# A change to a kernel

A Trainium2 kernel in raw Bass. Each change is traced through the code before it is run; then its result is given, and at the end why.

## The inputs

From the reference program:

~~~python
D_MODEL = 1024
BATCH = 1
SEQ = 256
DEPTH = 2
CHUNK = 64
N_MIXERS = 2
N_ATTN_LAYERS = (DEPTH + 1) // 2
N_REC_LAYERS = DEPTH // 2
N_HEADS = 16
HEAD_DIM = D_MODEL // N_HEADS
LEFT_CHUNKS = 8
BAND_CHUNKS = LEFT_CHUNKS + 1
BAND = BAND_CHUNKS * CHUNK
MAX_REL_DIST = 128
N_REL = 2 * MAX_REL_DIST + 1
NEG_INF = -1e30
D_RNN = D_MODEL
N_RG_BLOCKS = 8
RG_BLOCK = D_RNN // N_RG_BLOCKS
CONV_WIDTH = 4
RG_C = 8.0
D_FF = 4 * D_MODEL
RMS_EPS = 1e-6
N_A = DEPTH // 2
N_B = DEPTH - N_A
PLE_DIM = 256
RWKV_HEAD = 64
RWKV_HEADS = D_MODEL // RWKV_HEAD
DECAY_LORA = 64
ICLR_LORA = 64
GN_EPS = 64e-5
DIFF_HEAD = 64
DIFF_HEADS = D_MODEL // (2 * DIFF_HEAD)
ROPE_DIMS = DIFF_HEAD // 4
ROPE_THETA = 500000.0
Q_BLOCK = 128
NORM_EPS = 1e-6
SUBLN_EPS = 1e-5
_drawn_inputs = setup_inputs
def setup_inputs(seed=0):
    out = dict(first_inputs(seed))
    for name, value in second_inputs(seed + 1).items():
        if name != "x":
            out[name + "_2"] = value
    return out
def setup_inputs(seed=0):
    import zlib
    import numpy as np
    out = dict(_drawn_inputs(seed))
    spreads = {}
    factors = {'rec_b_ga': 8.0,
     'rec_b_gx': 8.0,
     'norm_post_2': 3.445,
     'a_lnx_g_2': 4.387,
     'a_lnx_b_2': 3.594,
     'kv_norm_2': 4.99,
     'b_subln_2': 6.981,
     'ple_norm_2': 3.707}
    for name, (base, spread) in spreads.items():
        noise = np.random.default_rng([zlib.crc32(name.encode()), seed]).standard_normal(out[name].shape)
        drawn = base * np.exp(spread * noise) if base else spread * noise
        out[name] = jnp.asarray(drawn.astype(out[name].dtype))
    for name, factor in factors.items():
        out[name] = (out[name] * factor).astype(out[name].dtype)
    return out
~~~

## The kernel

This version passes the check below. Parts that the changes do not touch are left out, as marked.

~~~python
from contextlib import ExitStack
import numpy as np
import concourse.bass as bass
from concourse import mybir
ALU = mybir.AluOpType
ACT = mybir.ActivationFunctionType
F32 = mybir.dt.float32
F32R = mybir.dt.float32r
AX = mybir.AxisListType
P = 128
SEQ, D = 256, 1024
NT, KT = SEQ // P, D // P
HALF = 512
HEADS, HD = 16, 64
EPS = 1e-6
PIECE = 1024
# ... lines 17 to 23 stand in the diff
    SPLITS.append(SPLITS[-1] + (_m // 4 not in PLAIN))
COLS = ["norm_mix0", "norm_mix1", "norm_mlp0", "norm_mlp1", "b_in_x", "b_in_y", "conv_w0", "conv_w1", "conv_w2",
        "conv_w3", "conv_b", "b_ga", "b_gx", "a_param", "norm_pre0", "norm_pre1", "kv_norm",
        "mu0", "mu1", "mu2", "mu3", "mu4", "mu5"]
ROWS = ["b_o", "norm_final", "w0", "a0", "k_k", "k_a", "r_k", "lnx_g", "lnx_b", "norm_post0", "ple_norm0",
# ... lines 29 to 62 left out
def build(nc, x, w, cols, rows, consts, relt, lora1, lora2, pT, lam, out):
    with ExitStack() as ctx:
        def sb(name, shape):
            return ctx.enter_context(nc.sbuf_tensor(name, shape, F32))
        def sem(name):
            return ctx.enter_context(nc.semaphore(name))
# ... lines 69 to 73 left out
        arena = sb("arena", [P, ARENA])
        arena_base = nc.sbuf_base - 4 * ARENA
        col = sb("col", [P, len(COLS), KT])
        row = sb("row", [P, 5, D])
        con = sb("con", [P, N_CONSTS])
        small = sb("small", [P, 1024])
        psum = ctx.enter_context(nc.psum_tensor("psum", [P, 8, HALF], F32))
# ... lines 81 to 92 left out
        def view(off, *dims):
            n = int(np.prod(dims))
            assert off + n <= ARENA, (off, dims)
            return shaped(arena[:, off:off + n], dims)
# ... lines 97 to 103 left out
        def read(v):
            return v.bitcast(F32)
# ... lines 106 to 112 left out
        S = 2048
        high_r = place_r("high_r", 12 * S, RING * PIECE)
        piece_landed = [sem(f"piece_landed{i}") for i in range(RING)]
        high_made, low_made, piece_used = sem("high_made"), sem("low_made"), sem("piece_used")
        x_landed = sem("x_landed")
        par_landed, con_landed = sem("par_landed"), sem("con_landed")
        row_landed = [sem(f"row_landed{i}") for i in range(5)]
# ... lines 120 to 144 left out
        def pe_transposes(pe, inst, src, ready=None):
            for b in range(4):
                if ready is not None:
                    ready(b)
                g = 4 * inst + b
                if PREVIOUS[g] is not None:
                    bank_out(pe, PREVIOUS[g])
                for j in range(2):
                    for t in range(NT):
                        ins = nc.tensor.transpose(psum[:, BANK_OF[g], (2 * j + t) * P:(2 * j + t + 1) * P],
                                                  src[:, t, (2 * b + j) * P:(2 * b + j + 1) * P], ident)
                ins.then_inc(tp_filled, 1)
# ... lines 157 to 165 left out
        def evacuate_pair(eng, inst, i, dst, b):
# ... lines 167 to 169 left out
            if i % 2 == 0:
                nc.scalar.copy(dd, filling(g)).then_inc(tp_act, 1)
# ... lines 172 to 225 left out
        qkv_act, qkv_dve = sem("qkv_act"), sem("qkv_dve")
        sc_done, sc_read, mx_ready, exp_done, pt_filled, pt_copied, pv_done, o_ready = (
            sem(n) for n in ("sc_done", "sc_read", "mx_ready", "exp_done", "pt_filled", "pt_copied", "pv_done", "o_ready"))
        bias_ready = [sem(f"bias_ready{i}") for i in range(2)]
        z_relu, zz_ready, z_high, z_low = sem("z_relu"), sem("zz_ready"), sem("z_high"), sem("z_low")
        mask_set = sem("mask_set")
        x_read, y_read, xc_ready, gates_read, og_high, og_low = (
            sem(n) for n in ("x_read", "y_read", "xc_ready", "gates_read", "og_high", "og_low"))
        xn_ready, pad_zero, decay_ready, decay_part, m2_ready, m_ready, g_ready = (
            sem(n) for n in ("xn_ready", "pad_zero", "decay_ready", "decay_part", "m2_ready", "m_ready", "g_ready"))
        lor_landed, lam_landed = sem("lor_landed"), sem("lam_landed")
        mix_ready, lora_filled, lora_out, lora2_filled, lora2_read, sig_ready, cum_filled, cum_prev, decays, last_filled, last_read = (
            sem(n) for n in ("mix_ready", "lora_filled", "lora_out", "lora2_filled", "lora2_read", "sig_ready",
                             "cum_filled", "cum_prev", "decays", "last_filled", "last_read"))
# ... lines 240 to 252 stand in the diff
                             "o_root", "od_ready", "o_taken", "rd_ready", "b_scaled"))
        lam_done = sem("lam_done")
        qn, kn, vn = (view(i * S, NT, D) for i in (0, 1, 2))
        qT, kT = view(3 * S, KT, SEQ), view(4 * S, KT, SEQ)
        on = view(5 * S, NT, D)
        bias = view(6 * S, HEADS, 384)
# ... lines 259 to 261 left out
        XH, XL, XBH, XBL = (shaped(place_r(name, at * S, S), (KT, SEQ)) for name, at in
                            (("x_high", 10), ("x_low", 11), ("xb_high", 6), ("xb_low", 7)))
        xT2, xTb2 = (XH, XL), (XBH, XBL)
# ... lines 265 to 269 left out
        QKV = [(qn, 0), (kn, 0), (vn, 0), (qn, 1), (kn, 1), (vn, 1)]
        QKV_BANK = [0, 2, 0, 2, 0, 0]
        O_BANK = [2, 3, 0, 1]
# ... lines 273 to 282 left out
        def piece_ready(pe, m):
            if m // 4 in PLAIN:
                pe.wait_ge(piece_landed[m % RING], 16 * (m // RING + 1))
            else:
                pe.wait_ge(low_made, SPLITS[m] + 1)
# ... lines 288 to 291 left out
        def pe_piece(pe, n, i, bank, lhs):
            m = 4 * n + i
            for t in range(NT):
                tt = slice(t * P, (t + 1) * P)
                for j in range(2):
                    k = 2 * i + j
                    if n in PLAIN:
                        pairs = ((lhs[:, k, tt], raw(m, 2, HALF)[:, j, :]),)
                    else:
                        pairs = parts([x_[:, k, tt] for x_ in lhs], (high(m, 2, HALF)[:, j, :], low(m, 2, HALF)[:, j, :]))
                    for q, (a, b) in enumerate(pairs):
                        ins = nc.tensor.matmul(psum[:, bank + t, :], a, b, start=(k == 0 and q == 0),
                                               stop=(k == KT - 1 and q == len(pairs) - 1))
            ins.then_inc(piece_used, 1)
        def pe_chunk(pe, n, c, lhs, banks_free, ready=None):
            for i in range(4):
                piece_ready(pe, 4 * n + i)
                if ready is not None:
                    ready(i)
                if i == 0 and banks_free is not None:
                    banks_free(pe, c)
                pe_piece(pe, n, i, 2 * (c % 2), lhs)
# ... lines 314 to 316 left out
        def pe_feature_tile(pe, m, out, ready=None):
            piece_ready(pe, m)
            for k in range(KT):
                if ready is not None and k % 2 == 0:
                    ready(k // 2)
                for q, (a, b) in enumerate(parts((high(m, KT, P)[:, k, :], low(m, KT, P)[:, k, :]), [x_[:, k, :] for x_ in xT2])):
                    ins = nc.tensor.matmul(out, a, b, start=(k == 0 and q == 0), stop=(k == KT - 1 and q == 2))
            ins.then_inc(piece_used, 1)
        xn = view(0, NT, D)
        xb = view(2 * S, KT, SEQ + 3)
        yg, xc, rg, ig, aa, th, bb_, hs = (view(i * S, KT, SEQ) for i in (4, 5, 6, 7, 8, 9, 0, 1))
        og = xc
        sp8, nsp8 = little(KT), little(KT)
        spt = [little(KT) for _ in range(5)]
        vN, kap, bet, kN = (view(i * S, NT, D) for i in (0, 1, 2, 3))
        Pd, Pi, Pp, aN, rN = (view(i * S, NT, D) for i in (4, 5, 6, 7, 8))
        gN, tmp1, tmp2, sg = view(9 * S, NT, D), view(9 * S, NT, D), view(10 * S, NT, D), view(11 * S, NT, D)
        yN = rN
        KR = view(4 * S, KT, 2, SEQ)
        bT, khT = view(6 * S, KT, SEQ), view(7 * S, KT, SEQ)
        xTs = view(XT, KT, SEQ + 1)
        dT = view(14 * S, KT, SEQ)
        xm = [view(13 * S, KT, SEQ), view(12 * S, KT, SEQ)]
        xn5 = view(4 * S, NT, D)
        lora2_sb = view(8 * S, 2, D)
        lora1_sb = view(9 * S, 2, KT, 64)
        lt = view(10 * S, 2, SEQ)
        WORK = 23040
        MN = view(10 * S, KT, 5, 64)
        M_OF, N_OF = {1: 3, 2: 0}, {0: 1, 1: 4, 2: 2}
        GR = 8
        U = [view(WORK + 4096 * b, GR, 5, HD) for b in range(2)]
# ... lines 349 to 356 stand in the diff
        pc = little(32).rearrange("p (f g) -> p f g", f=KT)
        nrm = [[little(16).rearrange("p (t h) -> p t h", t=NT) for _ in range(2)] for _ in range(2)]
        mu_y, vr_y, rt_y, rs_y = (little(32).rearrange("p (t h) -> p t h", t=NT) for _ in range(4))
        eN, ge = view(4 * S, NT, D), view(5 * S, NT, D)
        pss = [little(4).rearrange("p (c t) -> p c t", c=2) for _ in range(4)]
        posted = view(6 * S, NT, D)
# ... lines 363 to 367 left out
        DVE_AT = {s_: i for i, s_ in enumerate(["x0", "x1", 1, 2, 3, 4, 5, 6, 7, 8, 9, 10, 11])}
        ACT_AT = {s_: i for i, s_ in enumerate([2, 3, 4, 6, 8, 10, 11])}
        PE_AT = {s_: i for i, s_ in enumerate(["x0", "x1"] + list(range(1, 12)))}
        GROUPS = 2
        def slot(fi, hh, t):
            return 4 * hh + 2 * fi + t
        def core_wait(eng, sems, table, pp, b, step):
            eng.wait_ge(sems[b], pp * len(table) + table[step] + 1)
# ... lines 376 to 403 left out
        def project_act(act, c):
            dst, half = QKV[c]
# ... lines 406 to 408 left out
        def project_dve(dve, c):
            dst, half = QKV[c]
# ... lines 411 to 413 left out
        def attention_act(act, split_until):
            for hh in range(HEADS + 1):
# ... lines 416 to 428 left out
                if hh >= 1:
# ... lines 430 to 433 left out
                    nc.scalar.copy(sbuf_pt[:, g % 2, :], psum[:, 6 + g % 2, 0:384]).then_inc(pt_copied, 1)
        def mlp_act(act, m, split_until):
            for c in range(8):
                for b in range(2):
# ... lines 438 to 446 left out
                    nc.scalar.activation(zh[:, c % 2, u, :], zr[:, u, :], ACT.Square).then_inc(z_high, 1)
            split_until(min(w2_piece(m, 7, 3) + 1 + AHEAD, 4 * W_RKVG))
        def head_outputs(dve, settle, g):
# ... lines 450 to 453 left out
            src = psum[:, O_BANK[g], :].rearrange("p (h t d) -> p h t d", t=NT, d=HD)
            nc.vector.tensor_tensor(dst, src, rsum[:, 4 * g:4 * g + 4, :].unsqueeze(3).broadcast_to([P, 4, NT, HD]),
                                    ALU.mult).then_inc(o_ready, 1)
        def mlp_dve(dve, settle, m, i):
# ... lines 458 to 472 left out
            for t in range(NT):
                for c in range(2):
                    part = h[:, t, c * HALF:(c + 1) * HALF]
# ... lines 476 to 478 left out
                ins.then_inc(h_tile0 if t == 0 else h_ready, 1)
# ... lines 480 to 505 left out
        def _(sp):
# ... lines 507 to 509 left out
            for m in range(4 * W_TILES):
                if m in (8, 12):
                    half = slice(8 * (m == 12), 8 * (m == 12) + 8)
                    sp.dma_start(bias[:, half, :], relt[:, half, :]).then_inc(bias_ready[m == 12], 16)
# ... lines 514 to 523 left out
        def _(pool):
            made = [0]
            def low_until(until):
                for m in range(made[0], until):
                    if m // 4 not in PLAIN:
                        pool.wait_ge(high_made, SPLITS[m] + 1)
                        cuts = 1 if m // 4 in MLP_TILES else 2
                        for cut in range(cuts):
                            part = slice(cut * PIECE // cuts, (cut + 1) * PIECE // cuts)
                            ins = nc.gpsimd.tensor_tensor(low(m)[:, part], raw(m)[:, part], read(high(m))[:, part], ALU.subtract)
                        ins.then_inc(low_made, 1)
                made[0] = until
            def load_row(r):
                pool.dma_start(row[:, r % 5, :], bass.AP(rows.tensor, r * D, [[0, P], [1, D]])).then_inc(row_landed[r % 5], 16)
# ... lines 538 to 549 left out
            pool.wait_ge(hg_ready, 2)
# ... lines 551 to 555 left out
            for j in range(2):
                hl = slice(j * HALF, (j + 1) * HALF)
                pool.wait_ge(kk_unit, j + 1)
                nc.gpsimd.tensor_tensor(bet[:, :, hl], kap[:, :, hl], aN[:, :, hl], ALU.mult).then_inc(pool_step, 1)
                pool.wait_ge(pool_step, 1 + 2 * j)
                nc.gpsimd.tensor_tensor(bet[:, :, hl], bet[:, :, hl], Pi[:, :, hl], ALU.mult).then_inc(pool_step, 1)
# ... lines 562 to 567 left out
            pool.wait_ge(proj_act, 4)
            pool.wait_ge(bonus, 2)
            nc.gpsimd.tensor_tensor(bonus_v.rearrange("p t (h d) -> p t h d", d=HD), vN.rearrange("p t (h d) -> p t h d", d=HD),
                                    bon.unsqueeze(3).broadcast_to([P, NT, HEADS, HD]), ALU.mult).then_inc(bv_ready, 1)
            for pp in range(GROUPS):
                for b in range(2):
# ... lines 574 to 588 stand in the diff
            pool.wait_ge(con_landed, 16)
            cosb = C("cos").rearrange("p (t f) -> p t f", t=NT).unsqueeze(2).broadcast_to([P, NT, 8, 8])
            sinb = C("sin").rearrange("p (t f) -> p t f", t=NT).unsqueeze(2).broadcast_to([P, NT, 8, 8])
            made_steps = [4]
# ... lines 593 to 612 left out
            def gate_rows(j):
                sl = ROWS.index("subln")
                pool.wait_ge(kv_act, 7 + j)
                pool.wait_ge(row_landed[sl % 5], 16 * (sl // 5 + 1))
# ... lines 617 to 629 left out
        def _(act):
            engines["act"] = act
            steps = [0]
            def settle(ins):
                steps[0] += 1
                ins.then_inc(act_step, 1)
                act.wait_ge(act_step, steps[0])
            def moments(i, src=h, tiles_ready=None):
# ... lines 638 to 643 left out
                nc.scalar.activation(root[:, 2 * i:2 * i + 2], var[:, 2 * i:2 * i + 2], ACT.Sqrt).then_inc(stat_root, 1)
            made = [0]
            LAST = 4 * W_TILES
            def split_until(until):
                for m in range(made[0], min(until, LAST)):
                    if m // 4 not in PLAIN:
                        act.wait_ge(piece_landed[m % RING], 16 * (m // RING + 1))
                        if m >= RING:
                            used_piece(act, m - RING)
                        nc.scalar.copy(high(m), raw(m)).then_inc(high_made, 1)
                made[0] = max(made[0], until)
            def split_for(n):
                split_until(4 * n + 4 + AHEAD)
# ... lines 657 to 695 left out
            for q in range(2):
# ... lines 697 to 702 left out
                nc.scalar.activation(bb_[:, u, :], aa[:, u, :], ACT.Square).then_inc(g_ready, 1)
            for q in range(2):
                act.wait_ge(m2_ready, q + 1)
                nc.scalar.activation(th[:, 4 * q:4 * q + 4, :], th[:, 4 * q:4 * q + 4, :], ACT.Sqrt).then_inc(m_ready, 1)
            for i in range(4):
# ... lines 708 to 714 left out
                if i >= 2:
# ... lines 716 to 718 left out
                    nc.scalar.copy(XBH[:, u, :], og[:, u, :]).then_inc(og_high, 1)
# ... lines 720 to 725 left out
            for i, src in ((4, h), (5, hg)):
                for t in range(NT):
                    if i == 4:
                        act.wait_ge(*((h_tile0, 2), (h_ready, 4))[t])
                    else:
                        act.wait_ge(hg_ready, t + 1)
# ... lines 732 to 734 left out
            for i in (4, 5):
                act.wait_ge(stat_var, i + 1)
                nc.scalar.activation(root[:, 2 * i:2 * i + 2], var[:, 2 * i:2 * i + 2], ACT.Sqrt).then_inc(stat_root, 1)
# ... lines 738 to 741 left out
            def projected(c, dst):
                used(act, W_RKVG + c)
                nc.scalar.copy(dst[:, :, (c % 2) * HALF:(c % 2 + 1) * HALF], pair_out(c)).then_inc(proj_act, 1)
            def key_norm(j):
                hl = slice(j * HALF, (j + 1) * HALF)
                act.wait_ge(kk_raw, j + 1)
                nc.scalar.activation(tmp1[:, :, hl], kap[:, :, hl], ACT.Square).then_inc(kk_sq, 1)
                act.wait_ge(kk_var, j + 1)
                nc.scalar.activation(nrm[j][1], nrm[j][0], ACT.Sqrt).then_inc(kk_root, 1)
# ... lines 751 to 754 left out
            nc.scalar.copy(lt[0:64, 1, :], psum[0:64, 5, 0:SEQ]).then_inc(lora_out, 1)
            projected(1, kN)
            act.wait_ge(lora2_read, 1)
            nc.scalar.activation(sg, sg, ACT.Sigmoid).then_inc(sig_ready, 1)
# ... lines 759 to 769 left out
            act.wait_ge(last_filled, 1)
            nc.scalar.copy(pc.rearrange("p f g -> p (f g)"), psum[:, 4, 0:32]).then_inc(last_read, 1)
            key_norm(1)
# ... lines 773 to 780 stand in the diff
                        eight = lambda k: psum[:, B + k, :].rearrange("p (q n) -> p q n", q=GR)
                        if s_ == 2:
                            act.wait_ge(core_pool[b], pp + 1)
                            nc.scalar.copy(U[b][:, :, 1, :], eight(1))
                            ins = nc.scalar.copy(U[b][:, :, 3, :], eight(3))
                        elif s_ == 3:
# ... lines 787 to 795 left out
                        else:
                            nc.scalar.copy(MN[:, f0:f0 + 2, 0:3, :].rearrange("p f g i -> p f (g i)"),
                                           psum[:, B + 2, 0:384].rearrange("p (f n) -> p f n", f=2))
                            ins = nc.scalar.copy(yN[:, :, 2 * f0 * HD:(2 * f0 + 4) * HD],
                                                 psum[:, B, :].rearrange("p (t n) -> p t n", t=NT))
# ... lines 801 to 818 stand in the diff
            def square_half(src, c, t, e):
                nc.scalar.activation(view(8 * S, NT, D)[:, t, c * HALF:(c + 1) * HALF], src, ACT.Square,
                                     accum_out=pss[e][:, c, t:t + 1]).then_inc(part_sq, 1)
            def out_norm(i, first, e_n):
                for c in range(2):
                    split_for(first + c)
# ... lines 825 to 870 left out
            def heads_square(g):
                act.wait_ge(pv_done, HEADS + 4 * g + 4)
                dst = oD2[:, :, g * HALF:(g + 1) * HALF].rearrange("p t (h d) -> p h t d", d=P)
                src = psum[:, 2:4, :].rearrange("p b (h t d) -> p (b h) t d", h=2, t=NT)
                nc.scalar.activation(dst, src, ACT.Square).then_inc(o_sq, 1)
            def heads_root(g):
                act.wait_ge(o_var, g + 1)
                u = slice(4 * g, 4 * g + 4)
                nc.scalar.activation(rt_y[:, :, u], vr_y[:, :, u], ACT.Sqrt).then_inc(o_root, 1)
            for hh in range(HEADS + 2):
# ... lines 881 to 897 left out
                if hh < HEADS:
                    act.wait_ge(mx_ready, HEADS + hh + 1)
# ... lines 900 to 909 left out
                if hh >= 3 and hh % 2 == 1:
                    g = (hh - 3) // 2
                    act.wait_ge(pt_filled, HEADS + g + 1)
# ... lines 913 to 921 left out
        def _(dve):
            engines["dve"] = dve
            steps = [0]
            def settle(ins):
                steps[0] += 1
                ins.then_inc(dve_step, 1)
                dve.wait_ge(dve_step, steps[0])
# ... lines 929 to 935 left out
            def residual(first, chunks=2):
                for c in range(chunks):
                    used(dve, first + c)
                    for t in range(NT):
                        part = h[:, t, c * HALF:(c + 1) * HALF]
# ... lines 941 to 996 left out
            def row_of(name):
                r = ROWS.index(name)
                dve.wait_ge(row_landed[r % 5], 16 * (r // 5 + 1))
                return row[:, r % 5, :]
# ... lines 1001 to 1009 left out
            for i in range(4):
# ... lines 1011 to 1017 left out
                for tap in range(4):
                    wc = c8(f"conv_w{tap}")
                    for j in range(2):
                        f = 2 * i + j
                        src, o = xb[:, f, tap:tap + SEQ], xc[:, f, :]
# ... lines 1023 to 1060 left out
            for t in range(NT):
                nc.vector.tensor_tensor(hg[:, t, :], h[:, t, :], nf, ALU.mult).then_inc(hg_ready, 1)
# ... lines 1063 to 1067 left out
            nc.vector.tensor_scalar(var[:, 10:12], r45, 1.0 / D, EPS, ALU.mult, ALU.add).then_inc(stat_var, 1)
            dve.wait_ge(stat_root, 6)
            nc.vector.reciprocal(r5, root[:, 10:12]).then_inc(rstd_ready, 1)
# ... lines 1071 to 1103 left out
            for i, (dst, name) in enumerate(((sg, "w0"), (aN, "a0"))):
                r_ = row_of(name)
                dve.wait_ge(lora2_filled, i + 1)
                nc.vector.tensor_tensor(dst, four_banks, r_.unsqueeze(1).broadcast_to([P, NT, D]), ALU.add).then_inc(lora2_read, 1)
                if i == 0:
                    mix(4)
            def previous_sums():
                dve.wait_ge(cum_filled, 1)
                nc.vector.tensor_tensor(Pp, four_banks, sg, ALU.subtract).then_inc(cum_prev, 1)
            for j in range(2):
# ... lines 1114 to 1117 left out
                dve.wait_ge(proj_act, j + 1)
                nc.vector.tensor_tensor(kap[:, :, hl], kN[:, :, hl], over(row_of("k_k")), ALU.mult).then_inc(kk_raw, 1)
# ... lines 1120 to 1135 left out
            for j in range(2):
# ... lines 1137 to 1143 left out
                nc.vector.tensor_tensor(tmp1[:, :, hl], pr, kN[:, :, hl], ALU.mult).then_inc(proj_dve, 1)
                dve.wait_ge(proj_dve, j + 1)
                settle(nc.vector.tensor_tensor(tmp1[:, :, hl], tmp1[:, :, hl],
                                               row_of("r_k")[:, hl].unsqueeze(1).broadcast_to([P, NT, HALF]), ALU.mult))
                nc.vector.tensor_reduce(bon[:, :, 8 * j:8 * j + 8], heads(tmp1), AX.X, ALU.add).then_inc(bonus, 1)
            mix(5)
# ... lines 1150 to 1159 stand in the diff
                        if isinstance(s_, str):
                            fi = int(s_[1])
                            mk = C("mask_x").unsqueeze(1).broadcast_to([P, NT, 4 * HD])
                            for hh in range(2):
# ... lines 1164 to 1167 left out
                        elif s_ == 1:
                            src = psum[:, B:B + 4:2, 0:256].rearrange("p h (q n) -> p h q n", q=4)
# ... lines 1170 to 1174 left out
                        elif s_ == 3:
                            dve.wait_ge(core_pool[b], pp + 1)
# ... lines 1177 to 1188 left out
                        else:
                            nc.vector.tensor_copy(MN[:, f0:f0 + 2, 3:5, :].rearrange("p f g i -> p f (g i)"),
                                                  psum[:, B + 3, 0:256].rearrange("p (f n) -> p f n", f=2))
                            for c, src in enumerate((psum[:, B + 1, 0:256], psum[:, B + 3, 256:512])):
                                for fi in range(2):
                                    part = KR[:, f0 + fi, 1, :].rearrange("p (t c n) -> p t c n", t=NT, c=2)[:, :, c, :]
# ... lines 1195 to 1238 stand in the diff
                settle(nc.vector.tensor_tensor(ss[:, rows2], pss[e][:, 0, :], pss[e][:, 1, :], ALU.add))
                nc.vector.tensor_scalar(var[:, rows2], ss[:, rows2], 1.0 / D, EPS, ALU.mult, ALU.add).then_inc(stat_var, 1)
                dve.wait_ge(stat_root, i + 1)
                nc.vector.reciprocal(rstd[:, rows2], root[:, rows2]).then_inc(rstd_ready, 1)
# ... lines 1243 to 1282 left out
            nc.vector.tensor_reduce(lams, lamp, AX.X, ALU.add).then_inc(lam_sum, 1)
# ... lines 1284 to 1296 left out
            def heads_var(g):
# ... lines 1298 to 1301 left out
                nc.vector.tensor_scalar(vr_y[:, :, u], vr_y[:, :, u], 1.0 / P, 1e-5, ALU.mult, ALU.add).then_inc(o_var, 1)
            def heads_norm(g):
# ... lines 1304 to 1307 left out
                src = psum[:, 2:4, :].rearrange("p b (h t d) -> p (b h) t d", h=2, t=NT)
                per_head = rs_y[:, :, u].rearrange("p t h -> p h t").unsqueeze(3).broadcast_to([P, 4, NT, P])
                nc.vector.tensor_tensor(dst, src, per_head, ALU.mult).then_inc(o_taken, 1)
# ... lines 1311 to 1316 left out
            for hh in range(HEADS + 1):
                if hh < HEADS:
                    dve.wait_ge(sc_done, HEADS + hh + 1)
                    if hh >= 4:
                        dve.wait_ge(pt_filled, HEADS + hh // 2 - 1)
# ... lines 1322 to 1324 left out
                    dve.wait_ge(sc_read, HEADS + hh + 1)
                    nc.vector.tensor_reduce(nmx[:, hh, 1:2], buf[:, 0:256], AX.X, ALU.max, negate=True)
                    nc.vector.tensor_reduce(nmx[:, hh, 0:1], buf[:, 256:384], AX.X, ALU.max, negate=True).then_inc(mx_ready, 1)
                if hh >= 2 and hh % 2 == 0:
                    g = hh // 2 - 1
                    dve.wait_ge(exp_done, HEADS + 2 * g + 2)
                    if g >= 2:
                        dve.wait_ge(comb_ready, g - 1)
                    nc.vector.reciprocal(rd[g % 2], sums[:, 2 * g:2 * g + 2, :]).then_inc(rd_ready, 1)
# ... lines 1334 to 1351 left out
        def _(pe):
# ... lines 1353 to 1377 left out
            for hh in range(HEADS + 3):
                if hh < HEADS:
                    if hh >= 2:
                        pe.wait_ge(sc_read, hh - 1)
                    p0, f = HD * (hh % 2), hh // 2
# ... lines 1383 to 1417 left out
            pe_transposes(pe, T_O, on, lambda b: pe.wait_ge(o_ready, b + 1))
# ... lines 1419 to 1443 left out
            pe_linear(pe, W_RO, 2, xTb2, lambda pe, c: pe.wait_ge(y_read, 2 * c + 2), lambda i: pe.wait_ge(og_low, i // 2 + 1))
# ... lines 1445 to 1448 left out
            def mixed(name):
                return lambda i: pe.wait_ge(mix_ready, 4 * MIXES.index(name) + i + 1)
            def rkv_free(pe, c):
                if c >= 2:
                    pe.wait_ge(proj_act, c - 1)
# ... lines 1454 to 1493 left out
            pe_transposes(pe, T_BET, bet)
            pe.wait_ge(proj_dve, 2)
            pe.wait_ge(khat, 2)
            pe_transposes(pe, T_KAP, kap)
            pe_transposes(pe, T_RH, rN)
            pe_transposes(pe, T_KH, kN)
# ... lines 1500 to 1505 stand in the diff
                for s_ in STEPS:
                    for b in range(2):
                        f0, B = 4 * pp + 2 * b, 4 * b
                        dve_did = lambda st, p_=pp: core_wait(pe, core_dve, DVE_AT, p_, b, st)
                        act_did = lambda st, p_=pp: core_wait(pe, core_act, ACT_AT, p_, b, st)
# ... lines 1511 to 1517 left out
                        def both(k, lhs, rhs):
                            for fi, hh, t, q in many:
                                for c in range(2):
                                    ins = nc.tensor.matmul(block_(k, q, c), lhs(fi, hh, t, q, c), rhs(fi, hh, t, q, c),
                                                           start=True, stop=True)
                            return ins
# ... lines 1524 to 1552 left out
                        elif s_ == 3:
                            dve_did(2)
                            act_did(2)
                            pe.wait_ge(core_pool[b], pp + 1)
# ... lines 1557 to 1580 left out
                                    for c in range(2):
                                        n = P * (q % 4) + HD * w_
                                        ins = nc.tensor.matmul(psum[here[c], B + 1 + q // 4, n:n + HD], z_(q, c), rhs(c),
                                                               start=True, stop=True)
# ... lines 1585 to 1590 stand in the diff
                                    for c in range(2):
                                        g = 2 * t + c
                                        for hh in range(2):
                                            w_, hd = wu[here[c], slot(fi, hh, t), :], head(fi, hh)
                                            at = lambda n: psum[here[hh], B + 2 + c, (P if c else 192) * fi + 64 * (n - 3 * c):
# ... lines 1596 to 1609 left out
                                    for hh in range(2):
                                        q = slot(fi, hh, t)
                                        for c in range(2):
                                            o = psum[here[c], B, 256 * t + HD * (2 * fi + hh):256 * t + HD * (2 * fi + hh) + HD]
# ... lines 1614 to 1641 stand in the diff
                pe.wait_ge(part_gain, 4 * e_n + 4)
                for c in range(2):
                    for k in range(2):
                        m = 4 * tile + 2 * c + k
                        piece_ready(pe, m)
                        for t in range(NT):
                            ins = nc.tensor.matmul(psum[:, 2 * c + t, :], pT_sb[:, k, t * P:(t + 1) * P],
                                                   raw(m)[:, c * HALF:(c + 1) * HALF], start=(k == 0), stop=(k == 1))
                        ins.then_inc(piece_used, 1)
# ... lines 1651 to 1657 stand in the diff
            def kvqg_out(n):
                pe.wait_ge(kv_act, n)
                pe.wait_ge(kv_dve, min(n, 6))
            def kvqg_piece(c, i):
                piece_ready(pe, 4 * (W_KVQG + c) + i)
                pe_piece(pe, W_KVQG + c, i, KVQG_BANK[c], KVQG_X[c])
# ... lines 1664 to 1679 left out
            for hh in range(HEADS + 5):
                if hh < HEADS:
                    if hh >= 2:
                        pe.wait_ge(sc_read, HEADS + hh - 1)
                    p0, f = HD * (hh % 2), hh // 2
# ... lines 1685 to 1703 left out
                if hh in PV_AT2:
                    g = PV_AT2[hh]
                    pe.wait_ge(pt_copied, HEADS + g + 1)
# ... lines 1707 to 1712 left out
                if 3 <= hh < HEADS + 3 and hh % 2 == 1:
                    g = (hh - 3) // 2
                    pe.wait_ge(comb_ready, g + 1)
                    if g >= 2:
                        pe.wait_ge(pt_copied, HEADS + g - 1)
# ... lines 1718 to 1720 left out
            pe_transposes(pe, T_OB, oD, lambda b: pe.wait_ge(od_ready, b // 2 + 1))
# ... lines 1722 to 1724 left out
def layout(inp):
# ... lines 1726 to 1740 left out
    def ple(i):
        half = f("ple_w_2")[i].reshape(2, P, D).transpose(1, 0, 2).reshape(P, 2048)
# ... lines 1743 to 1790 left out
    at = 127 - np.arange(P)[:, None] + np.arange(SEQ)[None, :]
# ... lines 1792 to 1809 left out
~~~

## The check

Each version is built for the chip and then run in the instruction-level simulator with its race detector on. The run must end, and the outputs must be finite and agree with the reference within bounds. A version can fail by a data race, a semaphore race, a deadlock, NaN or inf, wrong values, a read of memory that it has not written, or a refusal by the build. The simulator fills memory that was never written with NaN and refuses most reads of bytes that still belong to an earlier tile.

## Change 1, to the kernel above

~~~diff
--- before.py
+++ after.py
@@ -17,7 +17,7 @@
 RING = 8
 W_QKV, W_O, W_MLP0, W_INX, W_GATES, W_INY, W_RO, W_MLP1 = 0, 6, 8, 24, 26, 27, 29, 31
 W_RKVG, W_OUT_A, W_PLE0, W_KVQG, W_OUT_B, W_PLE1, W_TILES = 47, 55, 57, 60, 68, 70, 73
-PLAIN = {W_GATES, W_PLE0, W_PLE1} | set(range(W_RKVG, W_RKVG + 6))
+PLAIN = {W_GATES, W_PLE0, W_PLE1} | set(range(W_RKVG, W_RKVG + 8))
 MLP_TILES = set(range(W_MLP0, W_MLP0 + 16)) | set(range(W_MLP1, W_MLP1 + 16))
 SPLITS = [0]
 for _m in range(4 * W_TILES):
@@ -240,13 +240,14 @@
         proj_act, proj_dve, kk_raw, kk_sq, kk_var, kk_root, kk_unit, k_ready, beta_kap, khat, bonus = (
             sem(n) for n in ("proj_act", "proj_dve", "kk_raw", "kk_sq", "kk_var", "kk_root", "kk_unit", "k_ready",
                              "beta_kap", "khat", "bonus"))
-        xg_high, xg_low, hg_ready, h_tile0 = sem("xg_high"), sem("xg_low"), sem("hg_ready"), sem("h_tile0")
+        hg_ready, h_tile0 = sem("hg_ready"), sem("h_tile0")
         part_sq, part_gain, h_half, gate_gain = sem("part_sq"), sem("part_gain"), sem("h_half"), sem("gate_gain")
         core_filled, core_dve, core_act, core_pool = ([sem(f"{n}{b}") for b in range(2)] for n in
                                                       ("core_filled", "core_dve", "core_act", "core_pool"))
         state_filled, state_ready, ys_filled, y_sq, y_var, y_root, y_ready, bv_ready, y_cent = (
             sem(n) for n in ("state_filled", "state_ready", "ys_filled", "y_sq", "y_var", "y_root", "y_ready",
                              "bv_ready", "y_cent"))
+        ys_taken = sem("ys_taken")
         e_act, gate_act, ge_ready = sem("e_act"), sem("gate_act"), sem("ge_ready")
         kv_act, kv_dve, roped, lam_sum, lam_exp, comb_ready, o_act, o_sq, o_var, o_root, od_ready, o_taken, rd_ready, b_scaled = (
             sem(n) for n in ("kv_act", "kv_dve", "roped", "lam_sum", "lam_exp", "comb_ready", "o_act", "o_sq", "o_var",
@@ -349,8 +350,10 @@
         OFF = [view(WORK + 4096 * b + 2560, 2, GR, HD) for b in range(2)]
         WU = [view(WORK + 4096 * b + 2560, GR, P) for b in range(2)]
         XX = [view(WORK + 4096 * b + 3584, GR, HD) for b in range(2)]
-        Sg = [None] + [view(WORK + 512 * g, KT, 64) for g in range(3)]
-        stmp = view(2 * S, KT, 64)
+        HF = KT // 2
+        Sg = [[None] + [view(at + 256 * g, HF, 64) for g in range(3)] for at in (WORK + 8192, WORK)]
+        stmp = [view(at + 768, HF, 64) for at in (WORK + 8192, WORK)]
+        STATE_BANK, YS_BANKS = [3, 4], [(3, 7), (5, 6)]
         xg = view(9 * S, KT, SEQ)
         bonus_v = row[:, 0:2, :]
         bon = little(32).rearrange("p (t h) -> p t h", t=NT)
@@ -574,15 +577,16 @@
                     core_wait(pool, core_dve, DVE_AT, pp, b, "x1")
                     nc.gpsimd.tensor_tensor(U[b][:, :, 0, :], U[b][:, :, 1, :], C("eye2").unsqueeze(1).broadcast_to([P, GR, HD]),
                                             ALU.add).then_inc(core_pool[b], 1)
-            for q in range(2):
-                pool.wait_ge(xg_high, q + 1)
-                u = slice(4 * q, 4 * q + 4)
-                nc.gpsimd.tensor_tensor(XBL[:, u, :], xg[:, u, :], read(XBH[:, u, :]), ALU.subtract).then_inc(xg_low, 1)
-                low_until(4 * W_RKVG + 26 + 6 * q)
+                if pp == 0:
+                    lb = ROWS.index("lnx_b")
+                    pool.wait_ge(bv_ready, 1)
+                    pool.wait_ge(row_landed[lb % 5], 16 * (lb // 5 + 1))
+                    nc.gpsimd.tensor_tensor(bonus_v, bonus_v, row[:, lb % 5, :].unsqueeze(1).broadcast_to([P, NT, D]),
+                                            ALU.add).then_inc(bv_ready, 1)
             low_until(4 * W_PLE0)
             used(pool, W_RKVG + 7)
             pool.dma_start(pT_sb, pT[:, 0]).then_inc(lor_landed, 16)
-            pool.wait_ge(y_ready, 1)
+            pool.wait_ge(y_ready, 2)
             for r in range(10, 14):
                 load_row(r)
             pool.dma_start(lamb, bass.AP(lam.tensor, 0, [[0, P], [64, 4], [1, 64]])).then_inc(lam_landed, 16)
@@ -773,8 +777,19 @@
             for inst, dst in TF:
                 for b in ODD_EVEN(inst)[0]:
                     evacuate(act, inst, b, dst)
+            def y_square(half):
+                act.wait_ge(y_cent, half + 1)
+                hl = slice(half * HALF, (half + 1) * HALF)
+                nc.scalar.activation(bet[:, :, hl], yN[:, :, hl], ACT.Square).then_inc(y_sq, 1)
+            def y_deviation(half):
+                act.wait_ge(y_var, half + 1)
+                u = slice(8 * half, 8 * half + 8)
+                nc.scalar.activation(rt_y[:, :, u], vr_y[:, :, u], ACT.Sqrt).then_inc(y_root, 1)
             for pp in range(GROUPS):
                 for s_ in (2, 3, 4, 6, 8, 10, 11):
+                    if pp == 1 and s_ == 11:
+                        y_square(0)
+                        y_deviation(0)
                     for b in range(2):
                         f0, B = 4 * pp + 2 * b, 4 * b
                         core_wait(act, core_filled, PE_AT, pp, b, s_)
@@ -801,18 +816,12 @@
                         ins.then_inc(core_act[b], 1)
             core_wait(act, core_filled, PE_AT, GROUPS - 1, 0, 11)
             core_wait(act, core_filled, PE_AT, GROUPS - 1, 1, 11)
-            for q in range(2):
-                u = slice(4 * q, 4 * q + 4)
-                nc.scalar.copy(XBH[:, u, :], xg[:, u, :]).then_inc(xg_high, 1)
-                split_until(4 * W_RKVG + 26 + 6 * q)
-            act.wait_ge(y_cent, 1)
-            nc.scalar.activation(bet, yN, ACT.Square).then_inc(y_sq, 1)
-            act.wait_ge(y_var, 1)
-            nc.scalar.activation(rt_y, vr_y, ACT.Sqrt).then_inc(y_root, 1)
+            y_square(1)
+            y_deviation(1)
             for j in range(2):
-                split_for(W_RKVG + 6 + j)
                 used(act, W_RKVG + 6 + j)
                 nc.scalar.activation(gN[:, :, j * HALF:(j + 1) * HALF], pair_out(j), ACT.Silu).then_inc(proj_act, 1)
+                split_until(4 * W_OUT_A + 4 * j + 4)
             def post_root(i):
                 act.wait_ge(stat_var, i + 1)
                 nc.scalar.activation(root[:, 2 * i:2 * i + 2], var[:, 2 * i:2 * i + 2], ACT.Sqrt).then_inc(stat_root, 1)
@@ -1150,10 +1159,65 @@
             for inst, dst in TF:
                 for b in ODD_EVEN(inst)[1]:
                     evacuate(dve, inst, b, dst)
+            pcg = lambda half, g: pc[:, half * HF:(half + 1) * HF, g:g + 1].broadcast_to([P, HF, 64])
+            yh = yN.rearrange("p t (h d) -> p t h d", d=HD)
+            heads8 = lambda half: slice(8 * half, 8 * half + 8)
+            ph = lambda a, half: a[:, :, heads8(half)].unsqueeze(3).broadcast_to([P, NT, 8, HD])
+            def first_state(half):
+                for b in range(2):
+                    core_wait(dve, core_act, ACT_AT, half, b, 11)
+                    core_wait(dve, core_dve, DVE_AT, half, b, 11)
+                dve.wait_ge(last_read, 1)
+                nc.vector.tensor_tensor(Sg[half][1], MN[:, half * HF:(half + 1) * HF, N_OF[0], :], pcg(half, 0),
+                                        ALU.mult).then_inc(state_ready, 1)
+            def next_state(half, g):
+                dve.wait_ge(state_filled, 2 * half + g)
+                src = psum[:, STATE_BANK[half], 256 * (g - 1):256 * g].rearrange("p (f n) -> p f n", f=HF)
+                settle(nc.vector.tensor_tensor(stmp[half], src, MN[:, half * HF:(half + 1) * HF, N_OF[g], :], ALU.add))
+                nc.vector.tensor_tensor(Sg[half][g + 1], stmp[half], pcg(half, g), ALU.mult).then_inc(state_ready, 1)
+            def take_outputs(half, par):
+                dve.wait_ge(ys_filled, half + 1)
+                for t, r_ in ((0, slice(64, P)), (1, slice(0, P))):
+                    part = yN[r_, t, half * HALF:(half + 1) * HALF].rearrange("p (f c d) -> p f c d", c=2, d=HD)[:, :, par]
+                    src = psum[r_, YS_BANKS[half][par], 256 * t:256 * t + 256].rearrange("p (f d) -> p f d", f=HF)
+                    ins = nc.vector.tensor_tensor(part, part, src, ALU.add)
+                ins.then_inc(ys_taken, 1)
+            def center(half):
+                dve.wait_ge(ys_taken, 2 * half + 2)
+                u = heads8(half)
+                settle(nc.vector.tensor_reduce(mu_y[:, :, u], yh[:, :, u], AX.X, ALU.add))
+                settle(nc.vector.tensor_scalar(mu_y[:, :, u], mu_y[:, :, u], 1.0 / HD, None, ALU.mult))
+                nc.vector.tensor_tensor(yh[:, :, u], yh[:, :, u], ph(mu_y, half), ALU.subtract).then_inc(y_cent, 1)
+            def variance(half):
+                dve.wait_ge(y_sq, half + 1)
+                u = heads8(half)
+                settle(nc.vector.tensor_reduce(vr_y[:, :, u], bet.rearrange("p t (h d) -> p t h d", d=HD)[:, :, u], AX.X, ALU.add))
+                nc.vector.tensor_scalar(vr_y[:, :, u], vr_y[:, :, u], 1.0 / HD, 64e-5, ALU.mult, ALU.add).then_inc(y_var, 1)
+            def scale_shift(half):
+                dve.wait_ge(y_root, half + 1)
+                u, hl = heads8(half), slice(half * HALF, (half + 1) * HALF)
+                settle(nc.vector.reciprocal(rs_y[:, :, u], rt_y[:, :, u]))
+                settle(nc.vector.tensor_tensor(yh[:, :, u], yh[:, :, u], ph(rs_y, half), ALU.mult))
+                settle(nc.vector.tensor_tensor(yN[:, :, hl], yN[:, :, hl],
+                                               row_of("lnx_g")[:, hl].unsqueeze(1).broadcast_to([P, NT, HALF]), ALU.mult))
+                dve.wait_ge(bv_ready, 2)
+                settle(nc.vector.tensor_tensor(yN[:, :, hl], yN[:, :, hl], bonus_v[:, :, hl], ALU.add))
             for pp in range(GROUPS):
                 for s_ in ("x0", "x1", 1, 2, 3, 4, 5, 6, 7, 8, 9, 10, 11):
                     for b in range(2):
                         f0, B = 4 * pp + 2 * b, 4 * b
+                        if pp == 1 and b == 0:
+                            if s_ == 1:
+                                first_state(0)
+                            if s_ in (6, 7):
+                                next_state(0, s_ - 5)
+                            if s_ in (9, 10):
+                                take_outputs(0, s_ - 9)
+                            if s_ == 11:
+                                center(0)
+                                variance(0)
+                        if pp == 1 and b == 1 and s_ == 11:
+                            scale_shift(0)
                         core_wait(dve, core_filled, PE_AT, pp, b, s_)
                         eight = lambda k: psum[:, B + k, :].rearrange("p (q n) -> p q n", q=GR)
                         Z = U[b][:, :, 0, :]
@@ -1195,44 +1259,18 @@
                                     ins = nc.vector.tensor_tensor(
                                         part, src[:, fi * P:(fi + 1) * P].rearrange("p (t n) -> p t n", t=NT), part, ALU.add)
                         ins.then_inc(core_dve[b], 1)
-            for b in range(2):
-                core_wait(dve, core_act, ACT_AT, GROUPS - 1, b, 11)
-                core_wait(dve, core_dve, DVE_AT, GROUPS - 1, b, 11)
-            dve.wait_ge(last_read, 1)
-            pcg = lambda g: pc[:, :, g:g + 1].broadcast_to([P, KT, 64])
-            nc.vector.tensor_tensor(Sg[1], MN[:, :, N_OF[0], :], pcg(0), ALU.mult).then_inc(state_ready, 1)
+            first_state(1)
             for g in (1, 2):
-                dve.wait_ge(state_filled, g)
-                for p0 in (0, HD):
-                    hp = slice(p0, p0 + HD)
-                    src = psum[hp, 4 + 2 * (g - 1) + p0 // HD, :].rearrange("p (f n) -> p f n", f=KT)
-                    ins = nc.vector.tensor_tensor(stmp[hp], src, MN[hp, :, N_OF[g], :], ALU.add)
-                settle(ins)
-                nc.vector.tensor_tensor(Sg[g + 1], stmp, pcg(g), ALU.mult).then_inc(state_ready, 1)
-            dve.wait_ge(ys_filled, 1)
+                next_state(1, g)
             for par in range(2):
-                for t, r_ in ((0, slice(64, P)), (1, slice(0, P))):
-                    part = yN[r_, t, :].rearrange("p (f c d) -> p f c d", c=2, d=HD)[:, :, par]
-                    ins = nc.vector.tensor_tensor(part, part, psum[r_, 4 + 2 * t + par, :].rearrange("p (f d) -> p f d", f=KT), ALU.add)
-            settle(ins)
-            yh = yN.rearrange("p t (h d) -> p t h d", d=HD)
-            ph = lambda a: a.unsqueeze(3).broadcast_to([P, NT, HEADS, HD])
-            settle(nc.vector.tensor_reduce(mu_y, yh, AX.X, ALU.add))
-            settle(nc.vector.tensor_scalar(mu_y, mu_y, 1.0 / HD, None, ALU.mult))
-            nc.vector.tensor_tensor(yh, yh, ph(mu_y), ALU.subtract).then_inc(y_cent, 1)
-            dve.wait_ge(y_sq, 1)
-            settle(nc.vector.tensor_reduce(vr_y, bet.rearrange("p t (h d) -> p t h d", d=HD), AX.X, ALU.add))
-            nc.vector.tensor_scalar(vr_y, vr_y, 1.0 / HD, 64e-5, ALU.mult, ALU.add).then_inc(y_var, 1)
-            dve.wait_ge(y_root, 1)
-            settle(nc.vector.reciprocal(rs_y, rt_y))
-            settle(nc.vector.tensor_tensor(yh, yh, ph(rs_y), ALU.mult))
-            both = lambda r_: r_.unsqueeze(1).broadcast_to([P, NT, D])
-            settle(nc.vector.tensor_tensor(yN, yN, both(row_of("lnx_g")), ALU.mult))
-            settle(nc.vector.tensor_tensor(yN, yN, both(row_of("lnx_b")), ALU.add))
-            dve.wait_ge(bv_ready, 1)
-            settle(nc.vector.tensor_tensor(yN, yN, bonus_v, ALU.add))
-            dve.wait_ge(proj_act, 6)
-            nc.vector.tensor_tensor(yN, yN, gN, ALU.mult).then_inc(y_ready, 1)
+                take_outputs(1, par)
+            center(1)
+            variance(1)
+            scale_shift(1)
+            for j in range(2):
+                hl = slice(j * HALF, (j + 1) * HALF)
+                dve.wait_ge(proj_act, 5 + j)
+                nc.vector.tensor_tensor(yN[:, :, hl], yN[:, :, hl], gN[:, :, hl], ALU.mult).then_inc(y_ready, 1)
             def add_normed(i, e):
                 dve.wait_ge(part_sq, 4 * e + 4)
                 rows2 = slice(2 * i, 2 * i + 2)
@@ -1500,6 +1538,25 @@
             evacuated(pe, T_KH)
             pe.wait_ge(proj_act, 4)
             pe.wait_ge(last_read, 1)
+            def state_step(half, g):
+                pe.wait_ge(state_ready, 3 * half + g)
+                for f in range(HF):
+                    for p0 in (0, HD):
+                        n = 256 * (g - 1) + 64 * f
+                        ins = nc.tensor.matmul(psum[p0:p0 + HD, STATE_BANK[half], n:n + 64], MN[p0:p0 + HD, half * HF + f, M_OF[g], :],
+                                               Sg[half][g][p0:p0 + HD, f, :], start=True, stop=True)
+                ins.then_inc(state_filled, 1)
+            def state_outputs(half):
+                pe.wait_ge(state_ready, 3 * half + 3)
+                for g in (1, 2, 3):
+                    t, c = g // 2, g % 2
+                    for hh in range(HEADS // 2):
+                        f, p0 = hh // 2, HD * (hh % 2)
+                        n = 256 * t + 64 * f
+                        ins = nc.tensor.matmul(psum[64 * c:64 * c + 64, YS_BANKS[half][hh % 2], n:n + 64],
+                                               KR[p0:p0 + HD, half * HF + f, 1, t * P + 64 * c:t * P + 64 * c + 64],
+                                               Sg[half][g][p0:p0 + HD, f, :], start=True, stop=True)
+                ins.then_inc(ys_filled, 1)
             STEPS = ["x0", "x1"] + list(range(1, 12))
             CORNERS = ((0, 0), (1, 1), (0, 1), (1, 0))
             for pp in range(GROUPS):
@@ -1585,6 +1642,8 @@
                         else:
                             act_did(10)
                             dve_did(10)
+                            if pp == 1:
+                                pe.wait_ge(ys_taken, 2)
                             for fi in range(2):
                                 f = f0 + fi
                                 for t in range(NT):
@@ -1614,28 +1673,25 @@
                                             nc.tensor.matmul(o, u[here[c], q, 4, :], vN[here[c], t, head(fi, hh)], start=True, stop=False)
                                             ins = nc.tensor.matmul(o, u[here[c], q, 2, :], wu[here[c], q, 64:128], start=False, stop=True)
                         ins.then_inc(core_filled[b], 1)
+                        if pp == 1 and b == 1 and s_ in (5, 6):
+                            state_step(0, s_ - 4)
+                        if pp == 1 and b == 1 and s_ == 7:
+                            state_outputs(0)
             for b in range(2):
                 core_wait(pe, core_dve, DVE_AT, GROUPS - 1, b, 11)
                 core_wait(pe, core_act, ACT_AT, GROUPS - 1, b, 11)
-            for g in (1, 2):
-                pe.wait_ge(state_ready, g)
-                for f in range(KT):
-                    for p0 in (0, HD):
-                        ins = nc.tensor.matmul(psum[p0:p0 + HD, 4 + 2 * (g - 1) + p0 // HD, f * 64:(f + 1) * 64], MN[p0:p0 + HD, f, M_OF[g], :],
-                                               Sg[g][p0:p0 + HD, f, :], start=True, stop=True)
-                ins.then_inc(state_filled, 1)
-            pe.wait_ge(state_ready, 3)
-            for g in (1, 2, 3):
-                t, c = g // 2, g % 2
-                for hh in range(HEADS):
-                    f, p0 = hh // 2, HD * (hh % 2)
-                    ins = nc.tensor.matmul(psum[64 * c:64 * c + 64, 4 + 2 * t + hh % 2, f * 64:(f + 1) * 64],
-                                           KR[p0:p0 + HD, f, 1, t * P + 64 * c:t * P + 64 * c + 64], Sg[g][p0:p0 + HD, f, :],
-                                           start=True, stop=True)
-            ins.then_inc(ys_filled, 1)
-            for j in range(2):
-                pe_chunk(pe, W_RKVG + 6 + j, j, xTb2, None, (lambda i: pe.wait_ge(xg_low, i // 2 + 1)) if j == 0 else None)
-            pe.wait_ge(y_ready, 1)
+            def gate_piece(j, i):
+                if j == 0:
+                    mixed("g")(i)
+                piece_ready(pe, 4 * (W_RKVG + 6 + j) + i)
+                pe_piece(pe, W_RKVG + 6 + j, i, 2 * j, xg)
+            state_step(1, 1)
+            gate_piece(0, 0)
+            state_step(1, 2)
+            gate_piece(0, 1)
+            state_outputs(1)
+            for n in range(2, 8):
+                gate_piece(n // 4, n % 4)
             def embed_pe(tile, e_n, T):
                 pe.wait_ge(lor_landed, 48 + 16 * e_n)
                 pe.wait_ge(part_sq, 8 * e_n + 4)
@@ -1651,7 +1707,7 @@
                 pe_transposes(pe, T, h, h_halves(pe, 6 + 2 * e_n))
                 pe.wait_ge(e_act, e_n + 1)
                 pe_linear(pe, tile + 1, 2, xT2, None, transposed(pe, T))
-            pe_transposes(pe, T_YA, yN)
+            pe_transposes(pe, T_YA, yN, lambda b: pe.wait_ge(y_ready, b // 2 + 1))
             pe_linear(pe, W_OUT_A, 2, xT2, None, transposed(pe, T_YA))
             embed_pe(W_PLE0, 0, T_H6)
             pe_transposes(pe, T_H7, h, h_halves(pe, 7))
~~~

### Trace

1. The diff, in order.
 - `PLAIN` gains chunks 53 and 54 (`W_RKVG + 6`, `+ 7`), so `SPLITS` shifts.
 - `xg_high` and `xg_low` go; `ys_taken` comes.
 - `Sg` and `stmp` become per half, at WORK+8192 and WORK; `STATE_BANK` = [3, 4], `YS_BANKS` = [(3, 7), (5, 6)].
 - Pool loses the xg subtraction, adds lnx_b into `bonus_v` (second `bv_ready`), and waits for `y_ready` 2.
 - ACT gets `y_square` and `y_deviation` per half, loses the copies of `xg` into `XBH`, and splits pieces later.
 - DVE does state, outputs and norm per half, half 0 inside the pp == 1 steps; `y_ready` counts to 2.
 - PE gets `state_step`, `state_outputs`, a `ys_taken` wait at step 11, and gate chunks that read `xg` directly in banks 0 to 3.
 - The T_YA transposes wait per half.

2. New arena places. S = 2048 and WORK = 23040. Half 0 holds `Sg` in 31232..32000 and `stmp` in 32000..32256; half 1 holds 23040..23808 and 23808..24064. `U[b]`, `OFF`, `WU` and `XX` fill 23040..31232, so half 0 starts just past them. `high_r` covers 24576..32768, so half 0 lies in `high` slots 6 and 7. The next printed `high` writer is `split_until(4 * W_OUT_A + 4 * j + 4)`, after `y_square(1)`. That needs `y_cent` 2, hence `ys_filled` 2, and the half 0 reads by PE precede that on its in-order matmul queue. Half 1 overlays `U[0]`; `first_state(1)` first waits for step 11 of both `core_act` and `core_dve`, which follow PE's step 11 reads. No overlap in time remains.

3. Do the state counts meet? `state_ready` goes 1, 2, 3 for half 0 and 4, 5, 6 for half 1, matching `3 * half + g`. `state_filled` goes 1, 2, 3, 4, matching `2 * half + g`. `ys_taken` reaches 2 in half 0 and 4 in half 1, matching `2 * half + 2`. DVE makes state 1 at step 1, PE uses it after step 5; DVE consumes at 6, PE runs the second after 6; DVE at 7, PE's outputs after 7; DVE takes them at 9 and 10. No cycle appears there.

4. Can step 11 deadlock? DVE at step 11, b = 0 runs `center(0)`, giving `y_cent` 1, then waits for `y_sq` 1. ACT reaches `y_square(0)` after its step 10, whose fills need only earlier DVE steps. ACT then needs `y_var` 1, which DVE gives before its own step 11 fill wait. `scale_shift(0)` waits for `y_root` 1 and `bv_ready` 2. Pool makes the second increment after its pp == 0 work; it needs only its own first increment and row 8, slot 3. PE's step 11 waits for `ys_taken` 2, given at DVE's step 10. The chain ends.

5. Banks 3 and 7 in mid-core. State results of half 0 go to bank 3 columns 0..511, and `state_outputs(0)` rewrites bank 3 only after `state_ready` 3, so DVE has read them. Step 11 targets `B + 2 + c`, guarded by `ys_taken`. The fills of steps 4 to 9 are left out, so whether they also touch banks 3 or 7 is not settled by printed lines, and nothing is rested on it.

6. `bonus_v` is row slots 0 and 1; lnx_b is index 8, slot 3; lnx_g is slot 2. Rows 10 to 13 go to slots 0 to 3, after `y_ready` 2, hence after the adds that read those slots. Pool's add takes SBUF operands only, so it is legal there.

7. Who writes `xg` before PE reads it? The printed call is `mix(5)`, and `mixed("g")(i)` waits on its `mix_ready` increments. The old PE code read split copies in `XBH` and `XBL`; the new code reads `xg` itself: `pe_piece(pe, W_RKVG + 6 + j, i, 2 * j, xg)`. The life of `xg` has therefore grown to the end of chunk 54. Question: does another tenant of 9S write in that time?

8. Two of the declarations at this place are `xg = view(9 * S, KT, SEQ)` and `gN, tmp1, ... = view(9 * S, NT, D), view(9 * S, NT, D)`. Both hold 2048 words from word 18432. ACT writes `gN[:, :, j * HALF:(j + 1) * HALF]` by Silu. For j = 0 that is words 0..511 and 1024..1535 of 9S. `xg[:, k, :]` is words 256k..256k+255, so the write hits k = 0, 1, 4 and 5.

9. What orders those? ACT's lines are `used(act, W_RKVG + 6 + j)` and then the Silu. The body of `used` is left out, but `projected(c)` and `residual` show it as the wait for one chunk's last `piece_used`. For j = 0 this is chunk 53. PE's loop `for n in range(2, 8)` goes on to chunk 54: `gate_piece(1, 0)` reads `xg` at k = 0 and 1, and `gate_piece(1, 2)` at k = 4 and 5. These reads come after the `piece_used` increment that releases ACT.

10. Could another ACT wait put the Silu after chunk 54? Before it stand `y_square(1)` (`y_cent` 2) and `y_deviation(1)` (`y_var` 2). Both descend from `ys_filled` 2, which PE raises before `gate_piece(0, 2)`, so they say nothing about chunk 54. `split_until` stands after the Silu. In PE's gate pieces the waits are `mix_ready` for j = 0 and piece readiness; chunk 54 waits for nothing from ACT. Thus the write of `gN` half 0 and the reads of `xg` for chunk 54 are unordered. The Trainium skill's overview says that the engines run in parallel with only semaphores between them, and that unsynced access to the same memory is a real hazard.

11. In the version before, this overlap was harmless: ACT made the `XBH` copies of `xg` itself before its Silu, Pool's `xg_low` had to come before the matmuls, and PE no longer needed 9S. For j = 1 the Silu waits for chunk 54, so it is clean. PSUM is also clean: chunk 53 is in banks 0 and 1, chunk 54 in 2 and 3, half 1 states in 4, 5 and 6.

12. Remaining: `split_until` for pieces 220..223 needs pieces 212..215 used, which is chunk 53, and the next four need chunk 54; both are already awaited. The T_YA waits give 1 for features 0..511 and 2 for the rest, matching the two `y_ready` increments.

13. Ranking. The deadlock and counting suspicions close on printed lines, and the bank question stays open without evidence. The `gN` write over `xg` has no ordering edge on any schedule, and it would corrupt the second gate half if ACT gets ahead. The race detector is expected to report it; the forecast is a data race between ACT's Silu and PE's gate matmuls.

Verdict before the run: it fails with a data race (chance of passing: 5 in 100).

### Result

The version failed with a data race.

~~~text
RaceCondition: Single-core race (core 0)
WRITE(arena) without proper synchronization with prior op READ(arena) which is PE instruction #5374, but this WRITE is only synchronized with PE instructions through #5372.
Prior Instruction I-10307 :  PE Matmult out=[dt.float32@psum_set+1024:[[4096, 128], [1, 512]]] in=[dt.float32@ring_set+512:[[8192, 128], [1, 512]], dt.float32@arena_set+18688:[[32800, 128], [1, 128]]] start_tensor_calc=False stop_tensor_calc=False tile_size=(128, 128) tile_position=(0, 0) 
Current Instruction I-2521 : ACT Activation wait:S[piece_used]>=216 out=[dt.float32@arena_set+18432:[[32800, 128], [1024, 2], [1, 512]]] in=[dt.float32@psum_set:[[4096, 128], [1, 1024]], 0, 1, 0] func=ActivationFunctionType.Silu  update:S[proj_act]++1
~~~

## Trying a fix

Steps 8 to 10 found this fault. ACT's j = 0 Silu writes `gN` from word 18432 after `piece_used` 216 (chunk 53). PE #5374 reads `xg` at 18688 (k = 1) for chunk 54. The Silu has to wait for chunk 54, `W_RKVG + 7`.

~~~diff
--- before.py
+++ after.py
@@ -820,5 +820,5 @@
             y_deviation(1)
             for j in range(2):
-                used(act, W_RKVG + 6 + j)
+                used(act, W_RKVG + 7)
                 nc.scalar.activation(gN[:, :, j * HALF:(j + 1) * HALF], pair_out(j), ACT.Silu).then_inc(proj_act, 1)
                 split_until(4 * W_OUT_A + 4 * j + 4)
~~~

Both Silu calls should now wait for `piece_used` 220, after PE's last read of `xg`. Chunk 54 uses banks 2 and 3 and plain pieces, so it needs nothing from either Silu, and the later split for pieces 220 onwards still follows. No new cycle shows. The remaining risk is a hidden second race: the T_YA transposes may start at `y_ready` 1 while the second Silu reads banks 2 and 3, and their banks are not printed. That risk seems small. Chance of passing: 86 in 100.

The patched version passed the check.

The run confirms that both Silu calls can wait for chunk 54 without a deadlock or a wrong value, and that the check finds no further fault; the patched version was not run on a chip. The patch cures the fault. It gives up any overlap of the first Silu, and of the splits of pieces 220 to 223, with chunk 54. The try said that the first Silu has to wait for chunk 54, which is slightly more than the rule asks: its last read of words that this Silu overwrites is in piece 218 (k = 4 and 5), so `piece_used` 219 would already order them. A place for `gN` off 9S, free for its whole life, would be another mend. The 220 rests on the left-out body of `used`.

## Why change 1 failed

Where two views share words of the arena, every read of the old tenant's shared words must be ordered before the new tenant's write to them. The change breaks this: it makes PE read `xg` through both gate chunks, while each Silu waits for its own chunk alone.

Before the change, ACT copied `xg` to `XBH` itself, and chunk 53 waited on Pool's `xg_low`, so both readers of `xg` had finished before the first Silu.

A run on a chip could go wrong in the same way: the Trainium skill's overview says that the engines run in parallel and that unsynced access to the same memory is a real hazard.

The trace in hindsight. Steps 8 and 9 decided it, and they hold: the shared 9S place, and a wait that reaches only chunk 53. Step 9 inferred the left-out body of `used`; the wait printed in the message agrees with it. Step 5 left open whether the left-out fills of the middle steps touch banks 3 or 7. The patched version keeps those lines and passes, which does not say whether they touch those banks, but shows that the check found no fault from them. The trace named no second fault, and the run of the patched version showed none.

To carry over. When a change drops a copy and lets PE read the source buffer directly, list every other view that overlaps it in the arena and check that each later write is ordered, directly or through other waits, after the last matmul that now reads the words it overwrites, and not only after the first chunk's.
